# Reordering the expert loop's token gather to run one expert ahead, with its own staging buffer for the gathered rows

A Trainium2 kernel in raw Bass, reviewed for correctness before it was run.

## The reference

~~~python
import jax, jax.numpy as jnp
from jax import lax
import numpy as np
D_MODEL = 1024
BATCH = 1
SEQ = 256
DEPTH = 1
CHUNK = 64
Q_BLOCK = 128
RWKV_WIDTH = D_MODEL // 2
RWKV_HEAD = 64
RWKV_HEADS = RWKV_WIDTH // RWKV_HEAD
DECAY_LORA = 64
AAA_LORA = 64
GATE_LORA = 128
DIFF_WIDTH = D_MODEL - RWKV_WIDTH
DIFF_HEAD = 64
DIFF_HEADS = DIFF_WIDTH // (2 * DIFF_HEAD)
MEM_LEN = 256
XATTN_HEADS = 4
XATTN_HEAD = D_MODEL // XATTN_HEADS
N_EXPERTS = 32
TOP_K = 4
D_FF = D_MODEL
SWIGLU_LIMIT = 7.0
SWIGLU_ALPHA = 1.702
MOE_BLOCK = 256
NORM_EPS = 1e-5
GN_EPS = 64e-5
RWKV_COL_SIZES = (RWKV_WIDTH, RWKV_WIDTH, RWKV_WIDTH, DECAY_LORA, AAA_LORA, GATE_LORA)
SHIFT_COLS = sum(RWKV_COL_SIZES)
IN_COLS = SHIFT_COLS + 3 * DIFF_WIDTH
kernel_name = "hybrid_rwkv7_diffattn_moe_block"
def rms_norm(x, g):
    xf = x.astype(jnp.float32)
    y = xf * lax.rsqrt(jnp.mean(xf * xf, axis=-1, keepdims=True) + NORM_EPS)
    return (y * g.astype(jnp.float32)).astype(x.dtype)
def token_shift(p):
    return jnp.pad(p, ((0, 0), (1, 0), (0, 0)))[:, :-1]
def split_cols(p, sizes):
    idx = np.cumsum(sizes)[:-1].tolist()
    return jnp.split(p, idx, axis=-1)
def rwkv7_group(p, mu, w0, w2, a0, a2, g2, k_k, k_a, r_k, lnx_g, lnx_b):
    B, T, _ = p.shape
    H, N = RWKV_HEADS, RWKV_HEAD
    p = p + (token_shift(p) - p) * mu
    r, k, v, wd, ad, gd = split_cols(p, RWKV_COL_SIZES)
    w = -jax.nn.softplus(-(w0 + jnp.tanh(wd) @ w2)) - 0.5
    decay = jnp.exp(-jnp.exp(w.astype(jnp.float32)))
    a = jax.nn.sigmoid(a0 + ad @ a2)
    g = jax.nn.sigmoid(gd) @ g2
    kk = (k * k_k).reshape(B, T, H, N).astype(jnp.float32)
    kk = kk / jnp.maximum(jnp.sqrt(jnp.sum(kk * kk, axis=-1, keepdims=True)), 1e-12)
    k = k * (1.0 + (a - 1.0) * k_a)
    hs = lambda t: jnp.moveaxis(t.reshape(B, T, H, N).astype(jnp.float32), 1, 0)
    rh, kh, vh, ah = hs(r), hs(k), hs(v), hs(a)
    xs = (rh, hs(decay), kh, vh, jnp.moveaxis(kk, 1, 0), ah)
    def step(S, inp):
        rt, wt, kt, vt, kkt, at = inp
        sa = jnp.einsum('bhvk,bhk->bhv', S, -kkt)
        S = S * wt[:, :, None, :] + sa[..., None] * (kkt * at)[:, :, None, :] + vt[..., None] * kt[:, :, None, :]
        return S, jnp.einsum('bhvk,bhk->bhv', S, rt)
    S0 = jnp.zeros((B, H, N, N), jnp.float32)
    _, y = lax.scan(step, S0, xs)
    mean = jnp.mean(y, axis=-1, keepdims=True)
    var = jnp.mean(jnp.square(y - mean), axis=-1, keepdims=True)
    yn = ((y - mean) * lax.rsqrt(var + GN_EPS)).reshape(T, B, H * N)
    yn = yn * lnx_g.astype(jnp.float32) + lnx_b.astype(jnp.float32)
    yn = jnp.moveaxis(yn, 0, 1).reshape(B, T, H, N)
    bonus = jnp.sum(jnp.moveaxis(rh * kh, 0, 1) * r_k.astype(jnp.float32), axis=-1, keepdims=True) * jnp.moveaxis(vh, 0, 1)
    out = (yn + bonus).reshape(B, T, H * N).astype(p.dtype) * g
    return out
def diff_attn_group(q, k, v, lam_q1, lam_k1, lam_q2, lam_k2, subln_g, lambda_init):
    B, T, _ = q.shape
    H, d = DIFF_HEADS, DIFF_HEAD
    NB = T // Q_BLOCK
    qh = jnp.transpose(q.reshape(B, T, H, 2, d), (0, 2, 3, 1, 4))
    kh = jnp.transpose(k.reshape(B, T, H, 2, d), (0, 2, 3, 1, 4))
    vh = jnp.transpose(v.reshape(B, T, H, 2 * d), (0, 2, 1, 3))
    lam = (jnp.exp(jnp.sum(lam_q1.astype(jnp.float32) * lam_k1.astype(jnp.float32)))
           - jnp.exp(jnp.sum(lam_q2.astype(jnp.float32) * lam_k2.astype(jnp.float32))) + lambda_init)
    scale = d ** -0.5
    qb = jnp.moveaxis(qh.reshape(B, H, 2, NB, Q_BLOCK, d), 3, 0)
    k_chunk = jnp.arange(T) // CHUNK
    def block(args):
        qi, bi = args
        s = jnp.einsum('bhcqd,bhckd->bhcqk', qi, kh).astype(jnp.float32) * scale
        q_chunk = (bi * Q_BLOCK + jnp.arange(Q_BLOCK)) // CHUNK
        allowed = k_chunk[None, :] <= q_chunk[:, None]
        s = jnp.where(allowed, s, -1e30)
        pr = jax.nn.softmax(s, axis=-1)
        attn = pr[:, :, 0] - lam * pr[:, :, 1]
        return jnp.einsum('bhqk,bhkd->bhqd', attn.astype(vh.dtype), vh)
    o = lax.map(block, (qb, jnp.arange(NB)))
    o = jnp.moveaxis(o, 0, 2).reshape(B, H, T, 2 * d)
    o = rms_norm(o, subln_g) * (1.0 - lambda_init)
    return jnp.transpose(o, (0, 2, 1, 3)).reshape(B, T, H * 2 * d)
def cross_attn(hn, memn, wq, wkv, wo):
    B, T, _ = hn.shape
    q = (hn @ wq).reshape(B, T, XATTN_HEADS, XATTN_HEAD)
    kv = memn @ wkv
    km, vm = jnp.split(kv, 2, axis=-1)
    km = km.reshape(B, MEM_LEN, XATTN_HEADS, XATTN_HEAD)
    vm = vm.reshape(B, MEM_LEN, XATTN_HEADS, XATTN_HEAD)
    s = jnp.einsum('bqhd,bkhd->bhqk', q, km).astype(jnp.float32) * (XATTN_HEAD ** -0.5)
    pr = jax.nn.softmax(s, axis=-1).astype(vm.dtype)
    o = jnp.einsum('bhqk,bkhd->bqhd', pr, vm).reshape(B, T, D_MODEL)
    return o @ wo
def moe(xn, router_w, router_b, w1, b1, w2, b2):
    B, T, D = xn.shape
    N = B * T
    xf = xn.reshape(N, D)
    logits = (xf @ router_w + router_b).astype(jnp.float32)
    top_v, top_i = lax.top_k(logits, TOP_K)
    gates = jax.nn.softmax(top_v, axis=-1).astype(xn.dtype)
    M = N * TOP_K
    flat_e = top_i.reshape(M).astype(jnp.int32)
    flat_tok = jnp.repeat(jnp.arange(N, dtype=jnp.int32), TOP_K)
    flat_g = gates.reshape(M)
    order = jnp.argsort(flat_e, stable=True)
    sorted_e = flat_e[order]
    counts = jnp.bincount(flat_e, length=N_EXPERTS).astype(jnp.int32)
    offsets = jnp.cumsum(counts) - counts
    padded_counts = ((counts + MOE_BLOCK - 1) // MOE_BLOCK) * MOE_BLOCK
    padded_end = jnp.cumsum(padded_counts)
    padded_off = padded_end - padded_counts
    dest = padded_off[sorted_e] + (jnp.arange(M, dtype=jnp.int32) - offsets[sorted_e])
    P = M + N_EXPERTS * MOE_BLOCK
    NBLK = P // MOE_BLOCK
    row_tok = jnp.full((P,), N, jnp.int32).at[dest].set(flat_tok[order])
    row_g = jnp.zeros((P,), xn.dtype).at[dest].set(flat_g[order])
    block_start = jnp.arange(NBLK, dtype=jnp.int32) * MOE_BLOCK
    block_e = jnp.minimum(jnp.sum(block_start[:, None] >= padded_end[None, :], axis=1), N_EXPERTS - 1)
    x_pad = jnp.concatenate([xf, jnp.zeros((1, D), xf.dtype)], axis=0)
    xin = x_pad[row_tok].reshape(NBLK, MOE_BLOCK, D)
    def expert_block(args):
        xb, e = args
        h = xb @ w1[e] + b1[e]
        gate, lin = jnp.split(h, 2, axis=-1)
        gate = jnp.minimum(gate, SWIGLU_LIMIT)
        lin = jnp.clip(lin, -SWIGLU_LIMIT, SWIGLU_LIMIT)
        act = gate * jax.nn.sigmoid(SWIGLU_ALPHA * gate) * (lin + 1.0)
        return act @ w2[e] + b2[e]
    yb = lax.map(expert_block, (xin, block_e)).reshape(P, D) * row_g[:, None]
    y = jax.ops.segment_sum(yb, row_tok, num_segments=N + 1)[:N]
    return y.reshape(B, T, D)
def setup_inputs(seed: int = 0) -> dict:
    key = jax.random.key(seed)
    ks = iter(jax.random.split(key, 40))
    L, D, E, F = DEPTH, D_MODEL, N_EXPERTS, D_FF
    nrm = lambda shape, s: jax.random.normal(next(ks), shape, jnp.float32) * s
    ratio = jnp.linspace(0.0, 1.0, RWKV_WIDTH, dtype=jnp.float32)
    return {
        "x": nrm((BATCH, SEQ, D), 1.0),
        "mem": nrm((BATCH, MEM_LEN, D), 1.0),
        "norm1_g": 1.0 + nrm((L, D), 0.02),
        "w_in": nrm((L, D, IN_COLS), D ** -0.5),
        "mu_shift": jax.random.uniform(next(ks), (L, SHIFT_COLS), jnp.float32),
        "w0": (-6.5 + 5.0 * ratio ** 0.9)[None, :] + nrm((L, RWKV_WIDTH), 0.1),
        "w2": nrm((L, DECAY_LORA, RWKV_WIDTH), 0.1 * DECAY_LORA ** -0.5),
        "a0": nrm((L, RWKV_WIDTH), 0.1),
        "a2": nrm((L, AAA_LORA, RWKV_WIDTH), AAA_LORA ** -0.5),
        "g2": nrm((L, GATE_LORA, RWKV_WIDTH), GATE_LORA ** -0.5),
        "k_k": 0.85 + nrm((L, RWKV_WIDTH), 0.02),
        "k_a": 1.0 + nrm((L, RWKV_WIDTH), 0.02),
        "r_k": nrm((L, RWKV_HEADS, RWKV_HEAD), 0.1),
        "lnx_g": 1.0 + nrm((L, RWKV_WIDTH), 0.02),
        "lnx_b": nrm((L, RWKV_WIDTH), 0.02),
        "lam_q1": nrm((L, DIFF_HEAD), 0.1),
        "lam_k1": nrm((L, DIFF_HEAD), 0.1),
        "lam_q2": nrm((L, DIFF_HEAD), 0.1),
        "lam_k2": nrm((L, DIFF_HEAD), 0.1),
        "subln_g": 1.0 + nrm((L, 2 * DIFF_HEAD), 0.02),
        "w_out": nrm((L, D, D), D ** -0.5),
        "norm2_g": 1.0 + nrm((L, D), 0.02),
        "mem_norm_g": 1.0 + nrm((L, D), 0.02),
        "wq_x": nrm((L, D, D), D ** -0.5),
        "wkv_x": nrm((L, D, 2 * D), D ** -0.5),
        "wo_x": nrm((L, D, D), D ** -0.5),
        "norm3_g": 1.0 + nrm((L, D), 0.02),
        "router_w": nrm((L, D, E), D ** -0.5),
        "router_b": nrm((L, E), 0.01),
        "moe_w1": nrm((L, E, D, 2 * F), D ** -0.5),
        "moe_b1": nrm((L, E, 2 * F), 0.01),
        "moe_w2": nrm((L, E, F, D), F ** -0.5),
        "moe_b2": nrm((L, E, D), 0.01),
        "final_g": 1.0 + nrm((D,), 0.02),
    }
def reference(x, mem, norm1_g, w_in, mu_shift, w0, w2, a0, a2, g2, k_k, k_a, r_k, lnx_g, lnx_b,
              lam_q1, lam_k1, lam_q2, lam_k2, subln_g, w_out, norm2_g, mem_norm_g, wq_x, wkv_x, wo_x,
              norm3_g, router_w, router_b, moe_w1, moe_b1, moe_w2, moe_b2, final_g):
    h = x
    for i in range(DEPTH):
        lambda_init = 0.8 - 0.6 * float(np.exp(-0.3 * i))
        xn = rms_norm(h, norm1_g[i])
        proj = xn @ w_in[i]
        p_rwkv = proj[..., :SHIFT_COLS]
        q_d, k_d, v_d = split_cols(proj[..., SHIFT_COLS:], (DIFF_WIDTH, DIFF_WIDTH, DIFF_WIDTH))
        y_rwkv = rwkv7_group(p_rwkv, mu_shift[i], w0[i], w2[i], a0[i], a2[i], g2[i],
                             k_k[i], k_a[i], r_k[i], lnx_g[i], lnx_b[i])
        y_diff = diff_attn_group(q_d, k_d, v_d, lam_q1[i], lam_k1[i], lam_q2[i], lam_k2[i],
                                 subln_g[i], lambda_init)
        h = h + jnp.concatenate([y_rwkv, y_diff], axis=-1) @ w_out[i]
        h = h + cross_attn(rms_norm(h, norm2_g[i]), rms_norm(mem, mem_norm_g[i]), wq_x[i], wkv_x[i], wo_x[i])
        h = h + moe(rms_norm(h, norm3_g[i]), router_w[i], router_b[i], moe_w1[i], moe_b1[i], moe_w2[i], moe_b2[i])
    return rms_norm(h, final_g)
_drawn_inputs = setup_inputs
def setup_inputs(seed=0):
    import zlib
    import numpy as np
    out = dict(_drawn_inputs(seed))
    spreads = {}
    factors = {'w2': 4.234,
     'k_k': 4.781,
     'k_a': 2.906,
     'lnx_g': 2.67,
     'norm2_g': 5.141,
     'mem_norm_g': 4.244,
     'moe_b1': 38.543,
     'moe_b2': 44.625,
     'final_g': 8.089,
     'norm3_g': 3.971,
     'router_b': 8.0}
    for name, (base, spread) in spreads.items():
        noise = np.random.default_rng([zlib.crc32(name.encode()), seed]).standard_normal(out[name].shape)
        drawn = base * np.exp(spread * noise) if base else spread * noise
        out[name] = __import__('jax').numpy.asarray(drawn.astype(out[name].dtype))
    for name, factor in factors.items():
        out[name] = (out[name] * factor).astype(out[name].dtype)
    return out
~~~

## The kernel before

This version passed the check below.

Parts that the change does not touch are left out, as marked.

~~~python
import itertools
from contextlib import ExitStack
import concourse.bass as bass
from concourse import mybir
F32 = mybir.dt.float32
BF16 = mybir.dt.bfloat16
I32 = mybir.dt.int32
U32 = mybir.dt.uint32
ALU = mybir.AluOpType
ACT = mybir.ActivationFunctionType
AX = mybir.AxisListType
P = 128
T = 256
NT = T // P
D = 1024
KC = D // P
RW = 512
NH = 8
NP = NH // 2
HD = 64
SHIFT = 3 * RW + 64 + 64 + 128
DH = 4
XH = 4
E = 32
CH = 32
NCH = T // CH
SUB = 16
F = 1024
TOPK = 4
EPS = 1e-5
GN_EPS = 64e-5
LAMBDA_INIT = 0.8 - 0.6
XSCALE = (D // XH) ** -0.5
DSCALE = 64 ** -0.5
NEG_EXP_HALF = -0.6065306597126334
UNSCALED = (2, 3, 6)
SLOT = 2048
RING = 12
PRE = 3
UNIT = 4 * SLOT
SLOTS = 6
SCRATCH = 1024
PER = 3
UNITS_ALL = PER * E
TURN = 2
TURNS = E // TURN
PARTED = (SLOTS, SLOTS + 2)
PAIR = 2 * PER
PAIR_ORDER = ((0, 0), (0, 1), (1, 0), (1, 1), (0, 2), (1, 2))
WCOL = 256
BLK = 64
PASSES = T // BLK
ROWS = [("norm1_g", KC), ("mu_shift", SHIFT // P), ("w0", 4), ("a0", 4), ("k_k", 4), ("k_a", 4), ("r_k", 4),
        ("lnx_g", 4), ("lnx_b", 4), ("norm2_g", KC), ("mem_norm_g", KC), ("norm3_g", KC), ("subln_g", 1)]
ROW = {}
NROWS = 0
# ... lines 57 to 59 left out
PRE_CHUNKS = {}
# ... lines 61 to 65 left out
ORDER = list(PRE_CHUNKS)
FIRST_PIECES = (slice(0, 1), slice(1, 2), slice(2, 4), slice(4, 6), slice(6, 8))
def program(nc, a, out):
    with ExitStack() as ctx:
        def sb(name, shape, dt=F32):
            return ctx.enter_context(nc.sbuf_tensor(name, shape, dt))
        sems = {}
        def sem(name):
            if name not in sems:
                sems[name] = ctx.enter_context(nc.semaphore(name))
            return sems[name]
        ring = sb("ring", [P, RING, SLOT])
        NF = 25088
        arena = sb("arena", [P, NF])
        ps = ctx.enter_context(nc.psum_tensor("ps", [P, 8, 512], F32))
# ... lines 81 to 113 left out
        AR = cut(AR0, NP, NT, 2, P)
        BT, KT = cut(BT0, NP, T), cut(KT0, NP, T)
        Bd, Kd = cut(BK0, NP, T), cut(BK0 + 1024, NP, T)
        xdiag, mdiag = cut(BK0, NT, P), side(6, NT, P)
        fm = side(6, T)
        first = cut(AR0, KC, T + WCOL)
        gT = cut(GT0, NP, T)
        gx = cut(E0, KC, T)
# ... lines 122 to 127 left out
        LGMH = side(4, NT, NH, 4 * CH)
# ... lines 129 to 147 left out
        krs, kra, krb = (cut(KT0 + 256 * n, T) for n in range(3))
        odn = cut(XT0, NT, RW)
        dsq = cut(P0 + 3072, 512)
        osq, ysq = cut(XT0 + 1024, P), side(11, HD)
        squares, squares2 = cut(P0, D), cut(P0 + D, D)
        mem_squares = side(7, D)
        sd = cut(P0 + 3072, NP, HD)
        bv = rT
        qx = cut(E0, KC, T)
        x2T = cut(E0 + 2048, KC, T)
        oT = cut(E0 + 2048, KC, T)
        px = [cut(P0 + 1024 * n, 2, 2, T) for n in range(XH // 2)]
        pxT = [cut(AR0 + 1024 * n, NT, 2, T) for n in range(XH // 2)]
        x3T = cut(P0, KC, T)
        squares4 = cut(P0 + SLOT, WCOL)
        R0 = E0 + 6144
        lgT = cut(P0 + SLOT + WCOL, NT, P)
        lg = cut(R0, NT, E)
        rt = cut(R0 + 64, 64)
        rest = cut(R0 + 128, NT, E)
        ge = cut(R0 + 192, NT, E)
        mask = cut(R0 + 256, NT, E)
        gate = cut(R0 + 320, NT, E)
        queue = cut(R0 + 384, NT, E)
        onehot = cut(R0 + 960, BLK)
        b1a = cut(R0 + 448, 512)
        M0 = P0 + SLOT
        xeT, sg, yy = (cut(M0 + 512 * n, 512) for n in range(3))
        ll, xe, ac, acT = xeT, yy, sg, sg
        gg = ps[:, 4, :]
        post = cut(R0, NT, PASSES + 1, E)
        flat = lambda v: v.rearrange("p a b -> p (a b)")
        gg2, sg2, acT2 = (side(5, 3 * 512)[:, 512 * n:512 * (n + 1)] for n in range(3))
        ac2 = sg2
        units = [flat(ring[:, 4 * u:4 * u + 4, :]) for u in range(3)] + [cut(XT0, UNIT), cut(BT0, UNIT)]
        y = units[2][:, 0:NT * D].rearrange("p (i d) -> p i d", i=NT)
        ident = sb("ident", [P, P])
        extra = sb("extra", [P, SLOT])
        masks = extra[:, 0:512].rearrange("p (a b) -> p a b", a=4)
        onesbd, keep = extra[:, 512:640], extra[:, 640:896]
        hselT = extra[:, 896:896 + P]
        hsel = extra[:, 1408:1440].rearrange("p (a b) -> p a b", a=NP)
        dst_ = extra[:, 1440:1504]
        diagonal = extra[:, 1568:1696].rearrange("p (a b) -> p a b", a=4)
        tail, dec = (extra[:, 1504 + 32 * n:1536 + 32 * n].rearrange("p (a b) -> p a b", a=NP) for n in range(2))
        picks = sb("picks", [P, NT * (BLK + P)])
        sel = picks[:, 0:NT * BLK].rearrange("p (a b) -> p a b", a=NT)
        selg = picks[:, NT * BLK:].rearrange("p (a b) -> p a b", a=NT)
        iota = sb("iota", [P, P])
        tri = sb("tri", [P, P])
        ones = sb("ones", [P, P])
        identE = sb("identE", [P, E + 1])
        prm = sb("prm", [P, NROWS])
        rws = sb("rws", [P, KC, E])
        GT = rws[:, :, :].rearrange("p a b -> p (a b)")
        more = sb("more", [P, SLOT])
        fing = sb("fing", [P, D])
        aside = sb("aside", [P, 3 * WCOL])
        sixth = (extra, cut(AR0, SLOT), more, cut(P0, SLOT))
        def quarter_at(n, k):
            u = n % SLOTS
            return sixth[k][:, :] if u == SLOTS - 1 else units[u][:, k * SLOT:(k + 1) * SLOT]
        def transfers(n):
            if n % SLOTS == SLOTS - 1:
                return 2, 2
            if SLOTS <= n < 2 * SLOTS:
                return 2, 3 if n in PARTED else 2
            if n == 3:
                return 1, 2
            return 1, 1 if 2 * SLOTS <= n < 3 * SLOTS or n >= UNITS_ALL - PAIR else 0
        def landings(n, half):
            return sum(transfers(m)[half] for m in range(n % SLOTS, n + 1, SLOTS))
        rbs = sb("rbs", [P, E])
        mu1 = sb("mu1", [P, SHIFT // P])
        w0h = sb("w0h", [P, 8])
        st = sb("st", [P, 64])
        lam = sb("lam", [P, 8])
        xst = sb("xst", [P, 16])
        wk = sb("wk", [P, 64])
        iota1, lim = wk, mu1
        npass = sb("npass", [1, 1], I32)
        blocks = nc.dram_tensor("blocks", (2, P // SUB, NT * NH, SUB, SUB), F32, kind="Internal").ap()
        filled = [sem(f"bank{b}_filled") for b in range(8)]
        drained = [sem(f"bank{b}_drained") for b in range(8)]
        where, count = {}, [0] * 8
        def place(name, bank):
            assert name not in where
            count[bank] += 1
            where[name] = (bank, count[bank])
        def chunk(label, bank=None):
            place(label, ORDER.index(label) % 2 if bank is None else bank)
        place("x_factors", 2)
        for q in range(2):
# ... lines 241 to 268 left out
        UNITS = [(0, (0, 1, 2, 3)), (1, (0, 1)), (1, (2, 3))]
# ... lines 270 to 364 left out
        def home(n):
            if ORDER[n] == "in2":
                return first[:, :, T:T + WCOL]
            return cut(apart[ORDER[n]], SLOT) if ORDER[n] in apart else ring[:, n % PRE, :]
        landed = [sem(f"slot{s}_landed") for s in range(PRE)]
# ... lines 370 to 379 left out
        def _(sp):
            sp.dma_start(prm[:, :], a["rows"]).then_inc(sem("rows_in"), 16)
            w1v, w2v = a["moe_w1"], a["moe_w2"]
            H = UNIT // 2
            def unit(n, half=None):
# ... lines 385 to 388 left out
                src = w1v[e, t] if t < 2 else w2v[e]
                return src if half is None else src[:, half * H:(half + 1) * H]
            def fill(n, k):
                sp.dma_start(quarter_at(n, k), unit(n)[:, k * SLOT:(k + 1) * SLOT]).then_inc(place_landed[2 * (n % SLOTS) + k // 2], 16)
            def load(n, half=None):
                u = n % SLOTS
                if u == SLOTS - 1:
                    for k in range(4) if half is None else (2 * half, 2 * half + 1):
                        fill(n, k)
                elif half is None:
                    sp.dma_start(units[u], unit(n)).then_inc(place_landed[2 * u], 16)
                else:
# ... lines 401 to 412 left out
            for n, (w, part) in enumerate(PRE_CHUNKS.values()):
                if n > PRE and ORDER[n] not in apart:
                    product(sp, ORDER[n - PRE])
                if ORDER[n] == "wo0":
# ... lines 417 to 424 left out
                if n == 0:
                    for m, ks in enumerate(FIRST_PIECES):
                        sp.dma_start(first[:, ks, :], a["first"][:, ks, :]).then_inc(sem(f"first{m}_in"), 16)
                    continue
                sp.dma_start(home(n), a[w][part]).then_inc(sem(f"{ORDER[n]}_landed") if ORDER[n] in apart else landed[n % PRE], 16)
# ... lines 430 to 445 left out
                if ORDER[n] in ("out3", "wq0"):
# ... lines 447 to 449 left out
                    load(early.pop(0))
            assert not early
            sp.wait_ge(sem("yy_ready"), 1)
            for c in range(2):
                sp.dma_start(yy[c * BLK:c * BLK + E, :], a["moe_b2"][0][:, c * 512:(c + 1) * 512]).then_inc(sem("b2_in"), 16)
            for g in range(4):
                sp.dma_start(b1a[g * E:(g + 1) * E, :], a["moe_b1"][0][:, g * 512:(g + 1) * 512]).then_inc(sem("b1_in"), 16)
# ... lines 457 to 505 left out
            np_ = sp.value_load(npass[0:1, 0:1], min_val=1, max_val=PASSES)
            with sp.If(np_ > 1):
                with sp.Fori(1, np_) as q:
                    sp.wait_ge(sem("yy_filled"), q * E)
                    def released_again(n):
# ... lines 511 to 601 left out
        def _(act):
# ... lines 603 to 790 left out
            for i in range(NT):
                s.activation(aside[:, :], h[:, i, 0:3 * WCOL], ACT.Square, accum_out=st[:, 40 + i:41 + i])\
                 .then_inc(sem("most_squares_ready"), 1)
                act.wait_ge(sem("most_squares_ready"), i + 1)
            copy(x3T[:, 4:6, :], "h2T2", two)
            for i in range(NT):
                copy(x3T[:, 6:8, i * P:(i + 1) * P], f"h2T3_{i}", lambda v: v[:, 0:2 * P].rearrange("p (k t) -> p k t", k=2))
                copy(lgT[:, i, :], f"expert_logits{i}", lambda v: v[:, 0:P])
            for i in range(NT):
                act.wait_ge(sem("top_ready"), i + 1)
                s.activation(ge[:, i, :], lg[:, i, :], ACT.Exp, bias=rt[:, 16 + i:17 + i]).then_inc(sem("gexp_ready"), 1)
            act.wait_ge(sem("sums_opened"), 4)
            for b in range(4):
                s.activation(ps[:, b, :], h[:, b // 2, b % 2 * 512:(b % 2 + 1) * 512], ACT.Copy).then_inc(sem("sums_begun"), 1)
            product(act, "gateT")
            s.activation(GT[:, :], ps[:, where["gateT"][0], 0:T], ACT.Copy).then_inc(sem("GT_ready"), 1)
            act.wait_ge(sem("npass_ready"), 1)
            np_ = act.value_load(npass[0:1, 0:1], min_val=1, max_val=PASSES)
            def sigmoid(it, src, dst):
                act.wait_ge(sem("gate_ready"), it + 1)
                s.activation(dst[:, :], src, ACT.Sigmoid, scale=1.702).then_inc(sem("sig_ready"), 1)
            def take_gates(it, bank=7):
                act.wait_ge(sem("GT_filled"), it + 1)
                s.activation(GT[:, :], ps[:, bank, 0:T], ACT.Copy).then_inc(sem("GT_ready"), 1)
            def take_gathered(it):
                act.wait_ge(sem("xe_filled"), it + 2)
                s.activation(xe[:, :], ps[:, 6, :], ACT.Copy).then_inc(sem("xe_ready"), 1)
            def take_turned(it, dst=acT, bank=7):
                act.wait_ge(sem("acT_filled"), it + 1)
                s.activation(dst[:, :], ps[:, bank, :], ACT.Copy).then_inc(sem("acT_ready"), 1)
            with act.Fori(0, np_) as q:
                with act.Fori(0, E - 1) as e:
                    it = act.snap(q * E + e)
                    sigmoid(it, gg, sg)
                    take_gates(it)
                    take_gathered(it)
                    take_turned(it)
                it = act.snap(q * E + (E - 1))
                sigmoid(it, gg2[:, :], sg2)
                take_turned(it, acT2, 4)
                take_gates(it, 5)
            for n, i in enumerate((1, 0)):
                act.wait_ge(sem(f"sum{i}_ready"), act.snap(np_ * 2))
                s.activation(units[1][:, i * D:(i + 1) * D], ps[:, 2 * i:2 * i + 2, :].rearrange("p a b -> p (a b)"), ACT.Square,
                             accum_out=st[:, 32 + i:33 + i]).then_inc(sem("out_stat_ready"), 1)
            act.wait_ge(sem("out_rstd_ready"), 2)
            act.wait_ge(sem("scaled_by_gain"), 2)
            for c in range(2):
                hv = y[:, 1, c * 512:(c + 1) * 512]
                s.activation(hv, hv, ACT.Copy, scale=st[:, 37:38]).then_inc(sem("y1_ready"), 1)
            for c in range(2):
                act.wait_ge(sem("y1_ready"), c + 1)
                act.dma_start(out[0, P:2 * P, c * 512:(c + 1) * 512], y[:, 1, c * 512:(c + 1) * 512]).then_inc(sem("out1_written"), 16)
        @block.tensor
        def _(pe):
            t = nc.tensor
            def weights(label):
                n = ORDER.index(label)
                if n == 0:
                    return home(n)
                if label in apart:
                    pe.wait_ge(sem(f"{label}_landed"), 16)
                else:
                    pe.wait_ge(landed[n % PRE], 16 * ring_uses(n))
# ... lines 855 to 906 left out
            for k in range(KC):
                for m, ks in enumerate(FIRST_PIECES):
                    if k == ks.start:
                        pe.wait_ge(sem(f"first{m}_in"), 16)
                pe.wait_ge(sem("gx_ready"), k + 1)
                for q in range(2):
# ... lines 913 to 980 left out
            def chunk_products(i):
                o = [begin(pe, f"LGMH{i}{q}") for q in range(2)]
                for j in range(NP):
                    for left, at in ((BT, j * P), (KT, j * P + 2 * CH)):
                        for c, r, tok in in_chunks(i):
                            for q, rows in halves():
                                ins = t.matmul(o[q][r, at:at + 2 * CH], left[rows, j, tok], AR[rows, j, i, :, r],
                                               start=True, stop=True, tile_position=(q * HD, c * CH))
                                if j == NP - 1 and left is KT and c == P // CH - 1:
                                    done(ins, f"LGMH{i}{q}")
            pe.wait_ge(sem("ops_ready"), 1)
# ... lines 992 to 1325 left out
            def gather_turn():
                for m in range(4):
                    ins = t.transpose(ps[:, 6, m * P:(m + 1) * P], xe[:, m * P:(m + 1) * P], ident[:, :])
                ins.then_inc(sem("xeT_filled"), 1)
            def gate_turn(bank=7):
# ... lines 1331 to 1333 left out
            def scatter():
                for i in range(NT):
                    for c in range(2):
                        rows = slice(c * BLK, (c + 1) * BLK)
                        t.matmul(ps[:, 2 * i + c, :], GT[rows, i * P:(i + 1) * P], yy[rows, :], start=False, stop=False,
                                 skip_group_check=True)
            pe.wait_ge(sem("sel_ready"), 2)
# ... lines 1341 to 1348 left out
            def arrived(n, q_, turns=None):
                u = n % SLOTS
                per = 2 if u == SLOTS - 1 else 1
                for half in range(2 if n in PARTED else 1):
                    p = 2 * u + half
                    before = pe.snap(q_ * pass_uses[p] + turns * per) if turns is not None else q_ * pass_uses[p]
                    pe.wait_ge(place_landed[p], before * 16 + landings(n, half) * 16)
                def rest():
                    p = 2 * u + 1
                    if u == SLOTS - 1 and turns is not None:
                        pe.wait_ge(place_landed[p], pe.snap(q_ * pass_uses[p] + turns * 2) * 16 + landings(n, 1) * 16)
                    elif transfers(n)[1] and n not in PARTED:
                        pe.wait_ge(place_landed[p], q_ * (16 * pass_uses[p]) + 16 * landings(n, 1))
                return lambda m: quarter_at(n, m), rest
            def first_layer(w, u, before_rest=lambda: None):
                for k in range(4 * u, 4 * u + 4):
                    if k % 4 == 2:
                        before_rest()
                    for b in range(2):
                        for c in range(2):
                            f0 = b * F + c * 512
                            col = (k % 4) * P + (k // 4) * BLK
                            ins = t.matmul(ps[c * BLK:(c + 1) * BLK, 4 + b, :], xeT[:, col:col + BLK], w(k % 4)[:, f0:f0 + 512],
                                           start=False, stop=(k == KC - 1), skip_group_check=True)
                        if k == 0:
                            ins.then_inc(sem("between_used"), 1)
                    if k in (1, 3):
                        ins.then_inc(eused, 1)
                    if k in (2, 5):
                        ins.then_inc(sem("between_used"), 1)
                    if k in (4, 6):
                        ins.then_inc(sem("slot_used"), 1)
                if u:
                    ins.then_inc(sem("hid_filled"), 1)
            def move_and_gather(it, begun=None):
                pe.wait_ge(sem("GT_ready"), it + 1)
                pe.wait_ge(sem("yy_ready"), it + 1)
                if begun is not None:
                    pe.wait_ge(sem("sums_begun"), 4)
                    pe.wait_ge(sem("yy_begun"), begun)
                scatter()
                pe.wait_ge(sem("selg_ready"), it * 2 + 2)
                gate_turn()
                pe.wait_ge(sem("sel_ready"), it * 2 + 4)
                gather()
            def turn_hidden(it, src=ac, bank=7):
                pe.wait_ge(sem("ac_ready"), it + 1)
                for m in range(4):
                    ins = t.transpose(ps[:, bank, m * P:(m + 1) * P], src[:, m * P:(m + 1) * P], ident[:, :])
                ins.then_inc(sem("acT_filled"), 1)
            def turn_gathered(taken_up):
                pe.wait_ge(sem("xe_ready"), taken_up)
                gather_turn()
            def second_layer(w, src=acT, before_rest=lambda: None):
                for k in range(KC):
                    if k == 4:
                        before_rest()
                    col = (k % 4) * P + (k // 4) * BLK
                    for c in range(2):
                        f0 = k % 2 * D + c * 512
                        ins = t.matmul(ps[c * BLK:(c + 1) * BLK, 7, :], src[:, col:col + BLK], w(k // 2)[:, f0:f0 + 512],
                                       start=(k == 0), stop=(k == KC - 1), skip_group_check=True)
                    if k == 0:
                        ins.then_inc(sem("between_used"), 1)
                    if k in (1, 5):
                        ins.then_inc(sem("slot_used"), 1)
                    if k == 3:
                        ins.then_inc(eused, 1)
                ins.then_inc(sem("yy_filled"), 1)
            def expert(it, weights_of, local, begun=None, block_begun=None):
                if block_begun is None:
                    pe.wait_ge(sem("xeT_ready"), it + 1)
                else:
                    pe.wait_ge(sem("xeT_begun"), block_begun)
                for u in range(2):
                    w, rest = weights_of(u)
                    if u and block_begun is not None:
                        pe.wait_ge(sem("xeT_ready"), it + 1)
                    first_layer(w, u, rest)
                move_and_gather(it, begun)
                pe.wait_ge(sem("GT_ready"), it + 2)
                turn_hidden(it)
                turn_gathered(local)
                bias(it + 1)
                w, rest = weights_of(2)
                pe.wait_ge(sem("acT_ready"), it + 1)
                second_layer(w, acT, rest)
            def last_pair(it, nxt, q_):
                last = UNITS_ALL - PAIR
                pe.wait_ge(sem("xeT_ready"), it + 1)
                w, rest = arrived(last, q_)
                first_layer(w, 0, rest)
                w, rest = arrived(last + 1, q_)
                first_layer(w, 1, rest)
                move_and_gather(it)
                pe.wait_ge(sem("GT_ready"), it + 2)
                turn_hidden(it)
                turn_gathered(pe.snap(q_ * (E - 1) + (E - 1)))
                bias(nxt)
                pe.wait_ge(sem("xeT_ready"), nxt + 1)
                w, rest = arrived(last + 2, q_)
                first_layer(w, 0, rest)
                w, rest = arrived(last + 3, q_)
                first_layer(w, 1, rest)
                pe.wait_ge(sem("acT_ready"), it + 1)
                w, rest = arrived(last + 4, q_)
                second_layer(w, acT, rest)
                pe.wait_ge(sem("gate_ready"), nxt + 1)
                turn_hidden(nxt, ac2, 4)
                pe.wait_ge(sem("yy_ready"), nxt + 1)
                scatter()
                pe.wait_ge(sem("selg_ready"), nxt * 2 + 2)
                pe.wait_ge(sem("lin_read"), nxt + 2)
                gate_turn(5)
                pe.wait_ge(sem("acT_ready"), nxt + 1)
                w, rest = arrived(last + 5, q_)
                second_layer(w, acT2, rest)
                pe.wait_ge(sem("GT_ready"), nxt + 2)
                bias(nxt + 1)
                pe.wait_ge(sem("yy_ready"), nxt + 2)
                for i in (1, 0):
                    for c in range(2):
                        rows = slice(c * BLK, (c + 1) * BLK)
                        t.matmul(ps[:, 2 * i + c, :], GT[rows, i * P:(i + 1) * P], yy[rows, :], start=False, stop=True,
                                 skip_group_check=True).then_inc(sem(f"sum{i}_ready"), 1)
                pe.wait_ge(sem("sel_ready"), nxt * 2 + 4)
                for i in range(NT):
                    gather_turned(i)
            with pe.Fori(0, np_) as q_:
                for j in range(2 * TURN):
                    expert(pe.snap(q_ * E + j), lambda u: arrived(PER * j + u, q_), pe.snap(q_ * (E - 1) + (j + 1)),
                           None if j else pe.snap(q_ * 2 + 2), None if j else pe.snap(q_ + 1))
                with pe.Fori(0, TURNS - 3) as r:
                    first = pe.snap(q_ * E + r * TURN + 2 * TURN)
                    for j in range(TURN):
                        expert(pe.snap(first + j) if j else first, lambda u: arrived(2 * SLOTS + PER * j + u, q_, r),
                               pe.snap(q_ * (E - 1) + r * TURN + (2 * TURN + j + 1)))
                last_pair(pe.snap(q_ * E + (E - 2)), pe.snap(q_ * E + (E - 1)), q_)
        @block.vector
        def _(dve):
            v = nc.vector
            n = [0]
            def link(ins):
                n[0] += 1
                ins.then_inc(sem("dve_step"), 1)
                dve.wait_ge(sem("dve_step"), n[0])
            def dlink(ins, name):
                drain(ins, name)
                taken(dve, name)
            four = lambda x: x.rearrange("p (h k) -> p h k", h=4)
            two = lambda x: x.rearrange("p (a b) -> p a b", a=2)
            def rsqrt(y, x, s1, s2):
                link(v.tensor_scalar(s1, x, -0.5, None, ALU.mult))
                link(v.tensor_scalar(y.bitcast(I32), x.bitcast(I32), -0.5, 1597463007.0, ALU.mult, ALU.add))
                for _ in range(3):
                    link(v.tensor_tensor(s2, y, y, ALU.mult))
                    link(v.tensor_tensor(s2, s2, s1, ALU.mult))
                    link(v.scalar_tensor_tensor(out=y, in0=s2, scalar=1.5, in1=y, op0=ALU.add, op1=ALU.mult))
            def rstd(c0, c1, width, eps):
                x = st[:, c0:c1]
                link(v.tensor_scalar(x, x, 1.0 / width, eps, ALU.mult, ALU.add))
                rsqrt(x, x, wk[:, 0:c1 - c0], wk[:, 32:32 + c1 - c0])
            def spread(nm, c0, diag):
                rstd(c0, c0 + NT, D, EPS)
                for i in range(NT):
# ... lines 1514 to 1516 left out
            for k in range(KC):
                for m, ks in enumerate(FIRST_PIECES):
                    if k == ks.start:
                        dve.wait_ge(sem(f"first{m}_in"), 16)
                r = ROW["norm1_g"] + k
                v.tensor_scalar(gx[:, k, :], first[:, k, 0:T], prm[:, r:r + 1], None, ALU.mult).then_inc(sem("gx_ready"), 1)
            link(v.tensor_scalar(mu1[:, :], prm[:, ROW["mu_shift"]:ROW["mu_shift"] + 14], -1.0, 1.0, ALU.mult, ALU.add))
            dve.sem_inc(sem("mu_ready"), 1)
# ... lines 1525 to 1787 left out
            def residual(w, s, dst, g):
# ... lines 1789 to 1796 left out
                take_half(s, 1, dst, g)
            v.memset(yy[:, :], 0.0).then_inc(sem("yy_ready"), 1)
            link(v.memset(lim[:, 0:1], 3e38))
            link(v.memset(lim[:, 1:2], -3e38))
# ... lines 1801 to 1900 left out
            def take_block_halves():
                dst = xeT[:, :].rearrange("p (m c t) -> p m c t", m=4, c=2)
                src = ps[:, 6, :].rearrange("p (m c t) -> p m c t", m=4, c=2)
                v.tensor_tensor(dst[:, :, 0], src[:, :, 0], gains[:, :, 0], ALU.mult).then_inc(sem("xeT_begun"), 1)
                v.tensor_tensor(dst[:, :, 1], src[:, :, 1], gains[:, :, 1], ALU.mult).then_inc(sem("xeT_ready"), 1)
            def take_block():
                v.tensor_tensor(xeT[:, :].rearrange("p (m c t) -> p m c t", m=4, c=2),
                                ps[:, 6, :].rearrange("p (m c t) -> p m c t", m=4, c=2), gains, ALU.mult).then_inc(sem("xeT_ready"), 1)
            np_ = dve.value_load(npass[0:1, 0:1], min_val=1, max_val=PASSES)
            def gates(it, e, q_):
                dve.wait_ge(sem("post_ready"), q_ + 1)
                dve.wait_ge(sem("GT_ready"), it + 1)
                for i in range(NT):
                    v.tensor_scalar(selg[:, i, :], iota[:, :], postv[i][:, bass.ds(it, 1)], gate[:, i, bass.ds(e, 1)],
                                    ALU.is_equal, ALU.mult).then_inc(sem("selg_ready"), 1)
            def choice(it):
                dve.wait_ge(sem("xe_filled"), it + 1)
                for i in range(NT):
                    v.tensor_scalar(sel[:, i, :], iota[:, 0:BLK], postv[i][:, bass.ds(it + 1, 1)], st[:, 6 + i:7 + i], ALU.is_equal, ALU.mult)\
                        .then_inc(sem("sel_ready"), 1)
            def swiglu(it, e, gg, sg, ac):
                dve.wait_ge(sem("hid_filled"), it + 1)
                v.tensor_scalar(gg, ps[:, 4, :], 7.0, None, ALU.min).then_inc(sem("gate_ready"), 1)
                v.tensor_scalar(ll[:, :], ps[:, 5, :], 7.0, -7.0, ALU.min, ALU.max).then_inc(sem("lin_read"), 1)
                v.tensor_copy(onehot[:, :], identE[:, bass.ds(e + 1, 1)].to_broadcast([P, BLK])).then_inc(sem("onehot_ready"), 1)
                dve.wait_ge(sem("lin_read"), it + 2)
                dve.wait_ge(sem("gate_ready"), it + 1)
                dve.wait_ge(sem("sig_ready"), it + 1)
                v.scalar_tensor_tensor(out=ll[:, :], in0=ll[:, :], scalar=1.0, in1=gg, op0=ALU.add, op1=ALU.mult)\
                    .then_inc(sem("swi_step"), 1)
                dve.wait_ge(sem("swi_step"), it + 1)
                v.tensor_tensor(ac[:, :], ll[:, :], sg[:, :], ALU.mult).then_inc(sem("ac_ready"), 1)
            def take_second(it):
                dve.wait_ge(sem("yy_filled"), it + 1)
                v.tensor_copy(yy[:, :], ps[:, 7, :]).then_inc(sem("yy_ready"), 1)
            with dve.Fori(0, np_) as q_:
                dve.wait_ge(sem("xe_filled"), dve.snap(q_ * E + 1))
                take_block_halves()
                dve.wait_ge(sem("b2_in"), 32)
                v.tensor_scalar(yy[:, :], yy[:, :], lim[:, 0:1], lim[:, 1:2], ALU.min, ALU.max).then_inc(sem("yy_begun"), 1)
                dve.wait_ge(sem("yy_begun"), q_ * 2 + 1)
                v.memset(lim[:, 0:2], 0.0).then_inc(sem("yy_begun"), 1)
                dve.wait_ge(sem("yy_begun"), q_ * 2 + 2)
                for k in range(PASSES + 1):
                    ins = v.tensor_scalar(post[:, :, k, :], queue[:, :, :], -1.0 - BLK * k, None, ALU.add)
                ins.then_inc(sem("post_ready"), 1)
                with dve.Fori(0, E - 2) as e:
                    it = dve.snap(q_ * E + e)
                    gates(it, e, q_)
                    choice(it)
                    swiglu(it, e, gg, sg, ac)
                    dve.wait_ge(sem("xeT_filled"), dve.snap(q_ * (E - 1) + e + 1))
                    take_block()
                    take_second(it)
                it, nxt = dve.snap(q_ * E + (E - 2)), dve.snap(q_ * E + (E - 1))
                gates(it, E - 2, q_)
                choice(it)
                swiglu(it, E - 2, gg, sg, ac)
                dve.wait_ge(sem("xeT_filled"), dve.snap(q_ * (E - 1) + (E - 1)))
                take_block()
                gates(nxt, E - 1, q_)
                choice(nxt)
                swiglu(nxt, E - 1, gg2[:, :], sg2, ac2)
                take_second(it)
                take_second(nxt)
            dve.wait_ge(sem("fing_in"), 16)
            for c in range(2):
                cols = slice(c * 512, (c + 1) * 512)
                dve.wait_ge(sem("out_stat_ready"), 1)
                v.tensor_tensor(y[:, 1, cols], ps[:, 2 + c, :], fing[:, cols], ALU.mult).then_inc(sem("scaled_by_gain"), 1)
            dve.wait_ge(sem("out_stat_ready"), 2)
            x, r, s2 = st[:, 34:36], st[:, 36:38], st[:, 38:40]
            link(v.tensor_scalar(x, st[:, 32:34], -0.5 / D, -0.5 * EPS, ALU.mult, ALU.add))
            link(v.tensor_scalar(r.bitcast(I32), x.bitcast(I32), -0.5, 519526879.0, ALU.mult, ALU.add))
            for _ in range(3):
                link(v.tensor_tensor(s2, r, r, ALU.mult))
                link(v.tensor_tensor(s2, s2, x, ALU.mult))
                link(v.scalar_tensor_tensor(out=r, in0=s2, scalar=1.5, in1=r, op0=ALU.add, op1=ALU.mult))
            dve.sem_inc(sem("out_rstd_ready"), 2)
            for c in range(2):
                cols = slice(c * 512, (c + 1) * 512)
                v.scalar_tensor_tensor(out=y[:, 0, cols], in0=ps[:, c, :], scalar=st[:, 36:37], in1=fing[:, cols], op0=ALU.mult,
                                       op1=ALU.mult).then_inc(sem("y0_ready"), 1)
_INS = ["x", "mem", "norm1_g", "w_in", "mu_shift", "w0", "w2", "a0", "a2", "g2", "k_k", "k_a", "r_k", "lnx_g", "lnx_b",
        "lam_q1", "lam_k1", "lam_q2", "lam_k2", "subln_g", "w_out", "norm2_g", "mem_norm_g", "wq_x", "wkv_x", "wo_x",
        "norm3_g", "router_w", "router_b", "moe_w1", "moe_b1", "moe_w2", "moe_b2", "final_g"]
def kernel(**inputs):
    import numpy as _np
    import concourse.bacc as _bacc
    from concourse import mybir as _mybir
    from concourse.bass_utils import run_bass_kernel_spmd as _run
    nc = _bacc.Bacc("TRN2", target_bir_lowering=False, num_devices=1, dynamic_dma_scratch_size=SCRATCH)
    arrays, aps = {}, {}
# ... lines 1994 to 2000 left out
    extra = {
        "first": _np.concatenate([_np.asarray(inputs["x"])[0].reshape(T, KC, P).transpose(2, 1, 0),
                                  in_chunks(_np.asarray(inputs["w_in"]))[PRE_CHUNKS["in2"][1]].reshape(P, KC, WCOL)], axis=2),
        "mem_turned": _np.asarray(inputs["mem"])[0].reshape(T, KC, P).transpose(2, 1, 0).reshape(P, KC * T),
# ... lines 2005 to 2009 left out
    for name in [n for n in _INS if n not in extra and n not in ROW and not n.startswith("lam_")] + list(extra):
# ... lines 2011 to 2013 left out
        aps[name] = nc.dram_tensor(f"in_{name}", v.shape, _mybir.dt.from_np(v.dtype), kind="ExternalInput").ap()
    out = nc.dram_tensor("out_0", (1, T, D), F32, kind="ExternalOutput").ap()
# ... lines 2016 to 2019 left out
~~~

## The change

The gathered rows `xe` leave the memory of `yy` and get their own place in `aside`, so that gathering no longer waits for the previous expert's output to be scattered. From the second expert of a pass on, the selection matrix is built one expert earlier. The gather into bank 6 runs at the end of the preceding expert, and ACT copies it out while the next first layer runs. The gathered block can then be transposed straight after the gate turn, so the next `xeT` is ready sooner.

~~~diff
--- before.py
+++ after.py
@@ -172,9 +172,9 @@
         onehot = cut(R0 + 960, BLK)
         b1a = cut(R0 + 448, 512)
         M0 = P0 + SLOT
         xeT, sg, yy = (cut(M0 + 512 * n, 512) for n in range(3))
-        ll, xe, ac, acT = xeT, yy, sg, sg
+        ll, ac, acT = xeT, sg, sg
         gg = ps[:, 4, :]
         post = cut(R0, NT, PASSES + 1, E)
         flat = lambda v: v.rearrange("p a b -> p (a b)")
         gg2, sg2, acT2 = (side(5, 3 * 512)[:, 512 * n:512 * (n + 1)] for n in range(3))
@@ -202,8 +202,9 @@
         GT = rws[:, :, :].rearrange("p a b -> p (a b)")
         more = sb("more", [P, SLOT])
         fing = sb("fing", [P, D])
         aside = sb("aside", [P, 3 * WCOL])
+        xe = aside[:, 0:512]
         sixth = (extra, cut(AR0, SLOT), more, cut(P0, SLOT))
         def quarter_at(n, k):
             u = n % SLOTS
             return sixth[k][:, :] if u == SLOTS - 1 else units[u][:, k * SLOT:(k + 1) * SLOT]
@@ -818,13 +819,18 @@
             def take_turned(it, dst=acT, bank=7):
                 act.wait_ge(sem("acT_filled"), it + 1)
                 s.activation(dst[:, :], ps[:, bank, :], ACT.Copy).then_inc(sem("acT_ready"), 1)
             with act.Fori(0, np_) as q:
-                with act.Fori(0, E - 1) as e:
+                it = act.snap(q * E)
+                sigmoid(it, gg, sg)
+                take_gates(it)
+                take_gathered(it)
+                take_turned(it)
+                with act.Fori(1, E - 1) as e:
                     it = act.snap(q * E + e)
+                    take_gathered(it)
                     sigmoid(it, gg, sg)
                     take_gates(it)
-                    take_gathered(it)
                     take_turned(it)
                 it = act.snap(q * E + (E - 1))
                 sigmoid(it, gg2[:, :], sg2)
                 take_turned(it, acT2, 4)
@@ -1379,17 +1385,18 @@
                     if k in (4, 6):
                         ins.then_inc(sem("slot_used"), 1)
                 if u:
                     ins.then_inc(sem("hid_filled"), 1)
-            def move_and_gather(it, begun=None):
+            def move(it, begun=None):
                 pe.wait_ge(sem("GT_ready"), it + 1)
                 pe.wait_ge(sem("yy_ready"), it + 1)
                 if begun is not None:
                     pe.wait_ge(sem("sums_begun"), 4)
                     pe.wait_ge(sem("yy_begun"), begun)
                 scatter()
                 pe.wait_ge(sem("selg_ready"), it * 2 + 2)
                 gate_turn()
+            def gather_next(it):
                 pe.wait_ge(sem("sel_ready"), it * 2 + 4)
                 gather()
             def turn_hidden(it, src=ac, bank=7):
                 pe.wait_ge(sem("ac_ready"), it + 1)
@@ -1414,9 +1421,9 @@
                         ins.then_inc(sem("slot_used"), 1)
                     if k == 3:
                         ins.then_inc(eused, 1)
                 ins.then_inc(sem("yy_filled"), 1)
-            def expert(it, weights_of, local, begun=None, block_begun=None):
+            def expert(it, weights_of, local, nxt, begun=None, block_begun=None):
                 if block_begun is None:
                     pe.wait_ge(sem("xeT_ready"), it + 1)
                 else:
                     pe.wait_ge(sem("xeT_begun"), block_begun)
@@ -1424,27 +1431,31 @@
                     w, rest = weights_of(u)
                     if u and block_begun is not None:
                         pe.wait_ge(sem("xeT_ready"), it + 1)
                     first_layer(w, u, rest)
-                move_and_gather(it, begun)
+                move(it, begun)
+                if block_begun is not None:
+                    gather_next(it)
+                turn_gathered(local)
                 pe.wait_ge(sem("GT_ready"), it + 2)
                 turn_hidden(it)
-                turn_gathered(local)
                 bias(it + 1)
                 w, rest = weights_of(2)
                 pe.wait_ge(sem("acT_ready"), it + 1)
                 second_layer(w, acT, rest)
+                pe.wait_ge(sem("xeT_ready"), it + 2)
+                gather_next(nxt)
             def last_pair(it, nxt, q_):
                 last = UNITS_ALL - PAIR
                 pe.wait_ge(sem("xeT_ready"), it + 1)
                 w, rest = arrived(last, q_)
                 first_layer(w, 0, rest)
                 w, rest = arrived(last + 1, q_)
                 first_layer(w, 1, rest)
-                move_and_gather(it)
+                move(it)
+                turn_gathered(pe.snap(q_ * (E - 1) + (E - 1)))
                 pe.wait_ge(sem("GT_ready"), it + 2)
                 turn_hidden(it)
-                turn_gathered(pe.snap(q_ * (E - 1) + (E - 1)))
                 bias(nxt)
                 pe.wait_ge(sem("xeT_ready"), nxt + 1)
                 w, rest = arrived(last + 2, q_)
                 first_layer(w, 0, rest)
@@ -1476,14 +1487,14 @@
                     gather_turned(i)
             with pe.Fori(0, np_) as q_:
                 for j in range(2 * TURN):
                     expert(pe.snap(q_ * E + j), lambda u: arrived(PER * j + u, q_), pe.snap(q_ * (E - 1) + (j + 1)),
-                           None if j else pe.snap(q_ * 2 + 2), None if j else pe.snap(q_ + 1))
+                           pe.snap(q_ * E + (j + 1)), None if j else pe.snap(q_ * 2 + 2), None if j else pe.snap(q_ + 1))
                 with pe.Fori(0, TURNS - 3) as r:
                     first = pe.snap(q_ * E + r * TURN + 2 * TURN)
                     for j in range(TURN):
                         expert(pe.snap(first + j) if j else first, lambda u: arrived(2 * SLOTS + PER * j + u, q_, r),
-                               pe.snap(q_ * (E - 1) + r * TURN + (2 * TURN + j + 1)))
+                               pe.snap(q_ * (E - 1) + r * TURN + (2 * TURN + j + 1)), pe.snap(first + (j + 1)))
                 last_pair(pe.snap(q_ * E + (E - 2)), pe.snap(q_ * E + (E - 1)), q_)
         @block.vector
         def _(dve):
             v = nc.vector
@@ -1943,19 +1954,20 @@
                 dve.wait_ge(sem("yy_begun"), q_ * 2 + 2)
                 for k in range(PASSES + 1):
                     ins = v.tensor_scalar(post[:, :, k, :], queue[:, :, :], -1.0 - BLK * k, None, ALU.add)
                 ins.then_inc(sem("post_ready"), 1)
+                dve.wait_ge(sem("post_ready"), q_ + 1)
+                choice(dve.snap(q_ * E))
                 with dve.Fori(0, E - 2) as e:
                     it = dve.snap(q_ * E + e)
                     gates(it, e, q_)
-                    choice(it)
                     swiglu(it, e, gg, sg, ac)
                     dve.wait_ge(sem("xeT_filled"), dve.snap(q_ * (E - 1) + e + 1))
                     take_block()
+                    choice(dve.snap(it + 1))
                     take_second(it)
                 it, nxt = dve.snap(q_ * E + (E - 2)), dve.snap(q_ * E + (E - 1))
                 gates(it, E - 2, q_)
-                choice(it)
                 swiglu(it, E - 2, gg, sg, ac)
                 dve.wait_ge(sem("xeT_filled"), dve.snap(q_ * (E - 1) + (E - 1)))
                 take_block()
                 gates(nxt, E - 1, q_)
~~~

## The check

The check is the build for the chip, then a run in the instruction-level simulator with its race detector on. The run must end, and the outputs must be finite and agree with the reference within bounds. The ways it can end:

A. it passes
B. a data race: two accesses to the same memory (SBUF, PSUM or DRAM) that nothing orders, a PSUM bank conflict among them
C. a semaphore race: a wait that different increments can meet, or an increment or clear that is not ordered with a wait and can change what the wait sees
D. deadlock or hang: instructions wait on each other for ever, whether the build finds the cycle, the simulator stops, or the run times out
E. NaN or inf turns up in an output or on the way
F. wrong values: finite, but they differ from the reference by more than the check allows
G. a read of memory that was never written or still holds another tile's data, or an access out of bounds
H. the build refuses the kernel: no space, an operand or instruction that the hardware rules do not allow, or a check of the builder such as low-precision accumulation
I. the chip stops the program with an error

## The review, before the run

**Counts, one pass, E = 32.**
- `xe_filled` enters pass q at qE+1. Expert 0 still gathers in place under `if block_begun is not None: gather_next(it)`, giving qE+2.
- Each `expert(it)` then ends with `gather_next(nxt)`, giving it+3. Experts 0 to 29 do this (four static, 13 × 2 in the loop), so the last gives qE+32. `last_pair` no longer gathers, and its `gather_turned` gives qE+33, the start of the next pass.
- ACT's `take_gathered(it)` waits for it+2, which is the gather at the end of `expert(it-1)`. The peeled call and `act.Fori(1, E - 1)` make 31 copies. `xe_ready` is then q·31+e+1, which matches `local`, and q·31+31 in `last_pair`.
- `sel_ready`: the peeled `choice(dve.snap(q_ * E))` gives 2qE+4. `choice(dve.snap(it + 1))` for e = 0 to 29 covers qE+1 to qE+30, and `choice(nxt)` covers qE+31. That is 32 per pass as before. `gather_next(30)` needs 64 in pass 0, which `choice(30)` supplies.

**Bank 6.** The cycle is PE gather, ACT copy, PE transposes, DVE `take_block`, PE gather.
- The transposes wait for `xe_ready`, and `take_block` waits for `xeT_filled`.
- The early gather waits on `pe.wait_ge(sem("xeT_ready"), it + 2)`, exactly what `take_block` in iteration it raises.
- For expert 0, the PE has already waited for `xeT_ready` at it+1 between the two first-layer units. `take_block_halves` has therefore left the bank before the in-place gather.

**`sel`.** `choice(it + 1)` rewrites it after `xe_filled` reaches it+2, so the gather that read the old contents has finished. The peeled choice also waits for `post_ready` before reading `post`. Its highest column is 4·32 = 128, inside 5·32.

**`xe` in `aside`.** It is 512 of 768 columns.
- The visible earlier writer is ACT's square, which waits for `most_squares_ready` after each of its two writes.
- Overwriting `xe` needs a later `xe_filled`. That gather follows the old transposes through `xeT_filled`, `take_block` and `xeT_ready`.
- This place deserves the least trust, because some code that could use `aside` is left out. It looks like a discard buffer for the squares.

**`yy`.** Scatter reads it after `yy_ready` at it+1. `take_second(it)` overwrites it only after `yy_filled` at it+1, which the PE raises later. Losing the `xe` alias removes a writer and no needed write: bank 7 fills all 128 rows in two halves.

**Bank 7.** `gate_turn` follows the `yy_ready` wait, `turn_hidden` still follows `GT_ready` at it+2, and `second_layer` follows `acT_ready`. Moving `turn_gathered` between them touches only bank 6. `bias(it+1)` still follows `turn_hidden`, so the `ac_ready` wait still protects `gg` in bank 4.

**`xeT`/`ll` and `sg`/`ac`/`acT`.** `swiglu` writes `ll` after `hid_filled`, and `take_block` follows it on DVE. The next sigmoid waits for `gate_ready`, behind `hid_filled` and so behind the previous second layer. These orders are unchanged.

**Possible cycles.**
- At the end of `expert(it)` the PE waits for `take_block(it)`, then `choice(it+1)`. DVE needs `xeT_filled` and `xe_filled` at it+2, both raised earlier in PE order. DVE reaches `take_second` afterwards, and its `yy_filled` precedes the PE's wait.
- ACT puts `take_gathered(it)` before `sigmoid(it)`. Its gather ends the previous expert and does not need this sigmoid.
- In expert 0 the order is gate turn, `take_gates`, gather, `take_gathered`, transposes, hidden turn. ACT's peeled order agrees.
- In the final pair, `turn_gathered` needs only the copy that opens ACT's e = 30 iteration.

**Later passes.** All four counters start at their expected values. No new gather crosses the pass boundary, and `gather_turned` still waits for `nxt * 2 + 4`.

**Build and numerics.** There are a few more snapped registers and a loop starting at 1, which SP already uses. Shapes and partitions of `xe` are unchanged. Operands and accumulation order per bank are the same, so results should be identical.

Chances: A 88, B 4, C 1, D 3, E 0.5, F 1.5, G 0.5, H 1.5, I 0.

Forecast: A

## The result

The version failed with a data race.

~~~text
RaceCondition: Single-core race (core 0)
WRITE(arena) without proper synchronization with prior op READ(arena) which is DVE instruction #411, but this WRITE is only synchronized with DVE instructions through #410.
Prior Instruction I-5385 : DVE TensorTensor wait:S[swi_step]>=R[DVE_tmp_5339] out=[dt.float32@arena_set+13824:[[25088, 128], [1, 512]]] in=[dt.float32@arena_set+13312:[[25088, 128], [1, 512]], dt.float32@arena_set+13824:[[25088, 128], [1, 512]]] op=AluOpType.mult  update:S[ac_ready]++1
Current Instruction I-5393 : DVE TensorTensor wait:S[xeT_filled]>=R[DVE_tmp_5390] out=[dt.float32@arena_set+13312:[[25088, 128], [1, 512]]] in=[dt.float32@ps_set+3072:[[4096, 128], [1, 512]], dt.float32@prm_set+66:[[75, 128], [1, 4], [4, 2], [0, 64]]] op=AluOpType.mult  update:S[xeT_ready]++1
~~~

## The repair

A later version passed the same check. Against the failing version:

~~~diff
--- before.py
+++ after.py
@@ -1955,25 +1955,27 @@
                 for k in range(PASSES + 1):
                     ins = v.tensor_scalar(post[:, :, k, :], queue[:, :, :], -1.0 - BLK * k, None, ALU.add)
                 ins.then_inc(sem("post_ready"), 1)
                 dve.wait_ge(sem("post_ready"), q_ + 1)
                 choice(dve.snap(q_ * E))
                 with dve.Fori(0, E - 2) as e:
                     it = dve.snap(q_ * E + e)
                     gates(it, e, q_)
                     swiglu(it, e, gg, sg, ac)
+                    dve.wait_ge(sem("ac_ready"), dve.snap(it + 1))
                     dve.wait_ge(sem("xeT_filled"), dve.snap(q_ * (E - 1) + e + 1))
                     take_block()
                     choice(dve.snap(it + 1))
                     take_second(it)
                 it, nxt = dve.snap(q_ * E + (E - 2)), dve.snap(q_ * E + (E - 1))
                 gates(it, E - 2, q_)
                 swiglu(it, E - 2, gg, sg, ac)
+                dve.wait_ge(sem("ac_ready"), dve.snap(it + 1))
                 dve.wait_ge(sem("xeT_filled"), dve.snap(q_ * (E - 1) + (E - 1)))
                 take_block()
                 gates(nxt, E - 1, q_)
                 choice(nxt)
                 swiglu(nxt, E - 1, gg2[:, :], sg2, ac2)
                 take_second(it)
                 take_second(nxt)
             dve.wait_ge(sem("fing_in"), 16)
             for c in range(2):
~~~

## Which parts matter

Each of these was run through the same check:

- only the part of the repair at lines 1964 to 1964 (from `dve.wait_ge(sem("xeT_filled"), dve.snap(q_ * (E - 1) + e + 1))`) of the failing version: failed with a data race, as before
- only the part of the repair at lines 1971 to 1971 (from `dve.wait_ge(sem("xeT_filled"), dve.snap(q_ * (E - 1) + (E - 1)))`) of the failing version: failed with a data race, as before

## Why

**The shared bytes.** The changed alias line still reads `ll, ac, acT = xeT, sg, sg`, so `ll` and `xeT` are the same 512 columns of `arena`. The last instruction of `swiglu` reads them: `v.tensor_tensor(ac[:, :], ll[:, :], sg[:, :], ALU.mult).then_inc(sem("ac_ready"), 1)`. The next DVE data instruction in the expert loop is `take_block`, which overwrites them from bank 6.

The tool names exactly this pair. The prior instruction reads `arena_set+13312` and `arena_set+13824` and raises `ac_ready`. The current one writes `arena_set+13312` from `ps_set+3072`, which is 6 × 512, bank 6.

**What used to order them.** DVE has only `xeT_filled` in front of `take_block`. In the passing version that was enough, by way of the PE:

1. `turn_hidden(it)` begins with `pe.wait_ge(sem("ac_ready"), it + 1)`.
2. `turn_gathered(local)` came after it and raised `xeT_filled`.

So when DVE saw `xeT_filled`, the `ac` multiply had completed.

**What the change did.** In both `expert` and `last_pair`, `turn_gathered` now stands above `turn_hidden`. The PE raises `xeT_filled` without having waited for this expert's `ac_ready`.

The waits that remain on the path cover only earlier DVE work:
- `yy_ready` at it+1 covers the previous `take_second` (for expert 0, the opening memset or the previous pass).
- `selg_ready` at it·2+2 covers `gates(it)`.
- `sel_ready`, for expert 0, covers `choice`.
- `xe_ready` comes from ACT. In the peeled iteration ACT has waited for `gate_ready`, an early step of `swiglu`.

DVE's latest wait on its own work is `dve.wait_ge(sem("swi_step"), it + 1)`, which covers the instruction just before the multiply. That fits "only synchronized with DVE instructions through #410" against a read by #411.

**The repair.** It adds `dve.wait_ge(sem("ac_ready"), dve.snap(it + 1))` before the `xeT_filled` wait, once in the loop and once in the tail for expert E − 2. Each `swiglu` raises `ac_ready` once, 32 times per pass. The value it+1 is therefore reached only when the multiply of expert `it` has completed, and with it the read of `ll`.

This is a cure, because the writer now waits for the reader's own completion. It cannot block for ever: the awaited increment belongs to an instruction DVE has already issued. The early turn of the gathered block on the PE is kept.

**Which lines matter.** Both waits are needed. With only the one at line 1964 the check failed with a data race as before, and so it did with only the one at line 1971. The two call sites of `take_block` each lost their order, through `expert` and `last_pair` respectively. The move of `xe` into `aside`, the earlier `choice` and `gather_next`, and the reshaped ACT loop are untouched by the repair and passed with it.

Moving `turn_gathered` back below `turn_hidden` at both places should restore the old order too, at the price of the overlap (not run).

**Not settled.** The output values of the failing version are not shown.

## On a chip

This is not settled. The Trainium skill's "VectorE: DVE Perf Modes" measures a same-engine read-after-write with no semaphore as unsafe, but gives no measurement for this case, a write after a read. By the code the multiply reads `ll` and `take_block` writes `xeT` as unit-step fp32 streams over the same 512 columns, so the write would probably trail the read; that is an inference from the code, not something shown.

## The review in hindsight

The review missed the fault and gave B four in a hundred. Two sentences went wrong.

The first is "`swiglu` writes `ll` after `hid_filled`, and `take_block` follows it on DVE", closed with "These orders are unchanged." It took DVE program order as the order between the `ac` multiply's read and `take_block`'s write. The code does not rely on program order just before that, there for a read after a write: between the two last instructions of `swiglu` stands `dve.wait_ge(sem("swi_step"), it + 1)`, a DVE wait on DVE's own result.

The second is "Moving `turn_gathered` between them touches only bank 6." It looked at the memory the moved transposes touch, and not at the semaphore they raise. `xeT_filled` also carried the completion of `ac_ready`, because `turn_hidden` waits for it in its first line. The diff moves `turn_gathered` above that wait, and the line `ll, ac, acT = xeT, sg, sg` stands in the same diff. Asking which wait for this expert's `ac_ready` now precedes `take_block` would have found none.

The place it trusted least, `aside`, was sound: the repaired version passes with `xe` there. Its counts for `xe_filled`, `xe_ready` and `sel_ready` agree with that pass.

## What to carry to other kernels

When an instruction that raises a semaphore is moved ahead of a wait, list everything that semaphore used to imply through that wait, and check each consumer that depended on it. An alias such as `ll` over `xeT` makes two neighbouring instructions of one engine a read and an overwrite, and the race detector used here does not accept program order between them. If the same helper is called at several places, check each of them for the lost wait: here restoring either one alone still failed.
